# A change to a kernel

A Trainium2 kernel in raw Bass. Each change is traced through the code before it is run; then its result is given, and at the end why.

## The inputs

From the reference program:

~~~python
D_MODEL = 1024
BATCH = 1
SEQ = 512
DEPTH = 1
HEAD_DIM = 64
ATTN_GROUPS = ((128, 1), (512, 4), (2048, 16))
HEADS_PER_GROUP = 4
N_ATTN_HEADS = HEADS_PER_GROUP * len(ATTN_GROUPS)
ATTN_WIDTH = N_ATTN_HEADS * HEAD_DIM
BLK = 128
ROPE_THETA = 10000.0
SGU_CHUNK = 128
SGU_GROUPS = 12
SGU_GROUP_DIM = 64
SGU_WIDTH = SGU_GROUPS * SGU_GROUP_DIM
IN_WIDTH = 3 * ATTN_WIDTH + 2 * SGU_WIDTH + 2 * D_MODEL
SPLITS = (ATTN_WIDTH, 2 * ATTN_WIDTH, 3 * ATTN_WIDTH, 3 * ATTN_WIDTH + 2 * SGU_WIDTH, 3 * ATTN_WIDTH + 2 * SGU_WIDTH + D_MODEL)
N_EXPERTS = 32
TOP_K = 4
D_EXPERT = D_MODEL
SWIGLU_LIMIT = 7.0
SWIGLU_ALPHA = 1.702
MOE_BLOCK = 128
EPS = 1e-6
NEG_INF = -1e30
kernel_name = "hybrid_dilated_attn_sgu_moe"
_drawn_inputs = setup_inputs
def setup_inputs(seed: int = 0) -> dict:
    key = jax.random.key(seed)
    ks = jax.random.split(key, 20)
    f32 = jnp.float32
    nrm = lambda k, shape, scale: jax.random.normal(k, shape, f32) * scale
    x = jax.random.normal(ks[0], (BATCH, SEQ, D_MODEL), f32)
    offset = jax.random.randint(ks[1], (BATCH, 1), 0, 1024, dtype=jnp.int32)
    positions = offset + jnp.arange(SEQ, dtype=jnp.int32)[None, :]
    return {
        "x": x,
        "positions": positions,
        "norm1_g": 1.0 + nrm(ks[2], (DEPTH, D_MODEL), 0.02),
        "w_in": nrm(ks[3], (DEPTH, D_MODEL, IN_WIDTH), D_MODEL ** -0.5),
        "q_norm_g": 1.0 + nrm(ks[4], (DEPTH, HEAD_DIM), 0.02),
        "k_norm_g": 1.0 + nrm(ks[5], (DEPTH, HEAD_DIM), 0.02),
        "sgu_ln_g": 1.0 + nrm(ks[6], (DEPTH, SGU_WIDTH), 0.02),
        "sgu_ln_b": nrm(ks[7], (DEPTH, SGU_WIDTH), 0.02),
        "w_spatial": nrm(ks[8], (DEPTH, SGU_GROUPS, SGU_CHUNK, SGU_CHUNK), SGU_CHUNK ** -0.5),
        "b_spatial": 1.0 + nrm(ks[9], (DEPTH, SGU_GROUPS, SGU_CHUNK), 0.1),
        "w_branch_a": nrm(ks[10], (DEPTH, ATTN_WIDTH, D_MODEL), ATTN_WIDTH ** -0.5),
        "w_branch_b": nrm(ks[11], (DEPTH, SGU_WIDTH, D_MODEL), SGU_WIDTH ** -0.5),
        "w_out": nrm(ks[12], (DEPTH, D_MODEL, D_MODEL), D_MODEL ** -0.5),
        "norm2_g": 1.0 + nrm(ks[13], (DEPTH, D_MODEL), 0.02),
        "w_router": nrm(ks[14], (DEPTH, D_MODEL, N_EXPERTS), D_MODEL ** -0.5),
        "b_router": nrm(ks[15], (DEPTH, N_EXPERTS), 0.01),
        "w_gate_up": nrm(ks[16], (DEPTH, N_EXPERTS, D_MODEL, 2 * D_EXPERT), D_MODEL ** -0.5),
        "b_gate_up": nrm(ks[17], (DEPTH, N_EXPERTS, 2 * D_EXPERT), 0.01),
        "w_down": nrm(ks[18], (DEPTH, N_EXPERTS, D_EXPERT, D_MODEL), D_EXPERT ** -0.5),
        "b_down": nrm(ks[19], (DEPTH, N_EXPERTS, D_MODEL), 0.01),
    }
def setup_inputs(seed=0):
    import zlib
    import numpy as np
    out = dict(_drawn_inputs(seed))
    spreads = {}
    factors = {'q_norm_g': 5.157, 'k_norm_g': 7.281, 'b_gate_up': 8.0, 'b_down': 8.0, 'sgu_ln_b': 3.037}
    for name, (base, spread) in spreads.items():
        noise = np.random.default_rng([zlib.crc32(name.encode()), seed]).standard_normal(out[name].shape)
        drawn = base * np.exp(spread * noise) if base else spread * noise
        out[name] = __import__('jax').numpy.asarray(drawn.astype(out[name].dtype))
    for name, factor in factors.items():
        out[name] = (out[name] * factor).astype(out[name].dtype)
    return out
~~~

## The kernel

This version passes the check below. Parts that the changes do not touch are left out, as marked.

~~~python
from contextlib import ExitStack
import numpy as np
import concourse.bass as bass
from concourse import mybir
P = 128
F32 = mybir.dt.float32
F32R = mybir.dt.float32r
I32 = mybir.dt.int32
U32 = mybir.dt.uint32
ALU = mybir.AluOpType
ACT = mybir.ActivationFunctionType
AX_X = mybir.AxisListType.X
WIDTHS = (64, 96, 128)
# ... lines 14 to 30 left out
    def __init__(self, eng, sem, before=0):
        self.eng, self.sem, self.before, self.n = eng, sem, before, 0
# ... lines 33 to 36 left out
def hybrid_layer(nc, x, positions, norm1_g, w_in, q_norm_g, k_norm_g, sgu_ln_g, sgu_ln_b, w_spatial,
                 b_spatial, w_branch_a, w_branch_b, w_out, norm2_g, w_router, b_router, w_gate_up,
                 b_gate_up, w_down, b_down, out):
    _, T, D = x.shape
    TT = T // P
    KD = D // P
    HD = q_norm_g.shape[1]
    HALF = HD // 2
    AW = w_branch_a.shape[1]
    KA = AW // P
    HEADS = AW // HD
    GROUPS = 3
    HPG = HEADS // GROUPS
    GW = HPG * HD
    SG = w_spatial.shape[1]
    SW = SG * HD
# ... lines 53 to 56 left out
    CW = 256
    PAIRS = D // CW
# ... lines 59 to 61 left out
    SCALE = float(HD) ** -0.5
    LIMIT, ALPHA = 7.0, 1.702
    COL_V = 3 * AW + SW
    COL_U = 3 * AW
    COL_GA = 3 * AW + 2 * SW
    COL_GB = COL_GA + D
# ... lines 68 to 70 left out
    with ExitStack() as ctx:
        def sb(name, shape, dt=F32):
            return ctx.enter_context(nc.sbuf_tensor(name, shape, dt))
        def sem(name):
            return ctx.enter_context(nc.semaphore(name))
        SLOT = 2 * F
        WORK = 20480
        with ExitStack() as parts:
            def part(name, tiles, width):
                return parts.enter_context(nc.sbuf_tensor(name, [P, tiles, width], F32R))
            merged_high = part("merged_high", KD, T)
            buf_h1 = part("buf_h1", KD, CW)
            attn_high = part("attn_high", KA, T)
            buf_h2 = part("buf_h2", KD, CW)
            buf_h3 = part("buf_h3", KD, CW)
            sgu_high = part("sgu_high", KA, T)
            buf_s = [part(f"buf_s{s}", KD, CW) for s in range(4)]
            h_high = part("h_high", KD, T)
            h_low = part("h_low", KD, T)
            merged_low = part("merged_low", KD, T)
            buf_h0 = part("buf_h0", KD, CW)
            attn_low = part("attn_low", KA, T)
            sgu_low = part("sgu_low", KA, T)
        ring = sb("ring", [P, RING, SLOT])
        flat = ring[:, :, :].rearrange("p s n -> p (s n)")
        qk = flat[:, 0:2 * TT * AW].rearrange("p (k t n) -> p k t n", k=2, t=TT)
        at = 2 * TT * AW
        vtok = flat[:, at:at + TT * AW].rearrange("p (t n) -> p t n", t=TT)
        at += TT * AW
        utok = flat[:, at:at + TT * SW].rearrange("p (t n) -> p t n", t=TT)
        at += TT * SW
        ztok = flat[:, at:at + TT * SW].rearrange("p (t n) -> p t n", t=TT)
        assert at + TT * SW <= 8 * SLOT
        xr = flat[:, 0:TT * D].rearrange("p (t n) -> p t n", t=TT)
        trig = flat[:, TT * D:TT * D + 4 * 8 * HALF].rearrange("p (a u c) -> p a u c", a=4, c=HALF)
        at_h2 = KD * T + CH + KA * T
# ... lines 107 to 121 stand in the diff
        wsp_raw = work[:, o_a:o_a + SG * P].rearrange("p (g s) -> p g s", g=SG)
        bsp_raw = work[0:SG, o_a + SG * P:o_a + SG * P + P]
        lnb = work[:, o_s:o_s + 2 * SW].rearrange("p (a n) -> p a n", a=2)
        hf = work[:, o_a:o_a + TT * D].rearrange("p (t n) -> p t n", t=TT)
        hfT = work[:, o_h:o_h + KD * T].rearrange("p (k t) -> p k t", k=KD)
        xgT = work[:, o_qk:o_qk + KD * P].rearrange("p (k c) -> p k c", k=KD)
        yrow = work[:, o_qk + D:o_qk + 2 * D]
        xg_tok = work[:, o_qk + 4 * D:o_qk + 5 * D]
        gu_tok = work[:, o_qk + 2 * D:o_qk + 4 * D].rearrange("p (b n) -> p b n", b=4)
        bsum = work[:, o_h:o_h + TT * D].rearrange("p (t n) -> p t n", t=TT)
        gate = work[:, o_h:o_h + D].rearrange("p (k c) -> p k c", k=KF)
# ... lines 133 to 143 left out
        sc = sb("sc", [P, 2, 1024])
# ... lines 145 to 147 left out
        ident = sb("ident", [P, P])
        upper = sb("upper", [P, P])
        ones = sb("ones", [P, P])
        wspT = sb("wspT", [P, SG, P])
# ... lines 152 to 159 left out
        pick = sb("pick", [HPG, 2, P])
        bsp = sb("bsp", [P, SG])
# ... lines 162 to 206 left out
        bank = ctx.enter_context(nc.psum_tensor("bank", [P, 8, 512], F32))
        y_acc = nc.dram_tensor("y_acc", [T + P, D], F32, kind="Internal").ap()
        hf_rows = nc.dram_tensor("hf_rows", [T + P, D], F32, kind="Internal").ap()
        y_halves = y_acc.rearrange("t (h n) -> (t h) n", h=2)
        s_x, s_g1, s_small, s_g2, s_bdn = (
            sem("x_loaded"), sem("g1_loaded"), sem("small_loaded"), sem("g2_loaded"), sem("bdn_loaded"))
        psum_clear, trig_ready, trig_done = sem("psum_clear"), sem("trig_ready"), sem("trig_done")
# ... lines 214 to 220 stand in the diff
        dve_step, act_step, pool_step = sem("dve_step"), sem("act_step"), sem("pool_step")
        dve_moe = sem("dve_moe_step")
        rms_sum, rms_var, rms_root, xr_ready = sem("rms_sum"), sem("rms_var"), sem("rms_root"), sem("xr_ready")
        setup_t, setup_e = sem("setup_transposed"), sem("setup_evacuated")
        hT_t, hT_e = sem("hT_transposed"), sem("hT_evacuated")
        proj_done, proj_read = sem("proj_done"), sem("proj_read")
# ... lines 227 to 229 left out
        score_done, max_done, prob_done = sem("score_done"), sem("max_done"), sem("prob_done")
        pt_t, pt_e, o_done, o_read = sem("probT_done"), sem("probT_evacuated"), sem("o_done"), sem("o_read")
        ztok_ready, utok_ready, ln_var, ln_root, ln_done = (
            sem("z_gelu"), sem("u_gelu"), sem("ln_var"), sem("ln_root"), sem("ln_done"))
        ml_t, ml_e, gexp_in, gexp, wrow_ready = sem("ml_t"), sem("ml_e"), sem("gexp_in"), sem("gexp"), sem("wrow_ready")
        mix_done, mix_read = sem("mix_done"), sem("mix_read")
        spread_done, spread_read = sem("spread_done"), sem("spread_read")
        sgu_t, sgu_e = sem("sgu_transposed"), sem("sgu_evacuated")
        gate_done, gate_read, y_done, y_read = sem("gate_done"), sem("gate_read"), sem("branch_done"), sem("branch_read")
        part_b, merged = sem("part_b"), sem("merged")
# ... lines 240 to 278 left out
        CONSTS = 5
# ... lines 280 to 286 left out
        def heads(ap, width):
            return ap[:, 0:HPG * width].rearrange("p (h w) -> p h w", h=HPG)
# ... lines 289 to 292 left out
        def chunk_src(n):
            if n < 9:
                return w_in, n * CW, KD
            if n < 12:
                return w_in, COL_V + (n - 9) * CW, KD
            if n < 15:
# ... lines 299 to 310 stand in the diff
        def high_at(n):
            return n % 3 if n < 9 else (n - 9) % 2 if n < 15 else 3 + (n - 15) % 4
        def k_tiles(n):
# ... lines 314 to 316 left out
        def low(n):
            return low_mem[raw_at(n)][:, 0:k_tiles(n), :]
        def high(n):
            return high_mem[high_at(n)][:, 0:k_tiles(n), :]
        def chunk_used(n):
            if n < 15:
                return proj_done, TT * (n + 1)
            if n < 15 + 4 * PAIRS:
                i, part = divmod(n - 15, 4)
                return (gate_done, y_done)[part // 2], 4 * i + 2 * (part % 2) + 2
            return out_done, OUT_ORDER.index((TT - 1, n - 15 - 4 * PAIRS)) + 1
        chunk_turn = [sum(raw_at(m) == raw_at(n) for m in range(n + 1)) for n in range(CHUNKS)]
        def split_high(eng, n, loaded=None):
            eng.wait_ge(s_chunk[raw_at(n)], 16 * chunk_turn[n] if loaded is None else loaded)
            eng.copy(high(n), raw(n)).then_inc(high_made, 1)
        def split_low(eng, n, made=None):
            eng.wait_ge(high_made, n + 1 if made is None else made)
            eng.tensor_tensor(low(n), raw(n), high(n).bitcast(F32), ALU.subtract).then_inc(low_made, 1)
        @block.sync
        def _(sp):
            for t in range(TT):
                sp.dma_start(xs[:, t, :], x[0, t * P:(t + 1) * P, :]).then_inc(s_x, 16)
            last = {}
            for n in range(CHUNKS):
                w, c, k = chunk_src(n)
                at = raw_at(n)
                if at in last:
                    sp.wait_ge(*chunk_used(last[at]))
# ... lines 345 to 358 left out
            branches, outs = (y_done, 4 * PAIRS), [chunk_used(CHUNKS - PAIRS + c) for c in range(PAIRS)]
# ... lines 360 to 364 left out
            sp.wait_ge(y_read, 4 + 4 * PAIRS)
# ... lines 366 to 395 left out
        def _(pool):
            step = Steps(pool, pool_step)
            pool.sem_inc(rows_free, 1)
            pool.sem_inc(merged, 1)
            step(pool.memset(ident[:, :], 0.0))
            pool.affine_select(out=ident[:, :], in_=ident[:, :], compare_op=ALU.not_equal, fill=1.0, base=0,
                               pattern=[[-1, P]], channel_multiplier=1).then_inc(consts, 1)
# ... lines 403 to 407 left out
            ins.then_inc(consts, 1)
# ... lines 409 to 421 left out
            pool.iota(pcol[:, 1:2], pattern=[[1, 1]], base=T + 1, channel_multiplier=1,
                      allow_small_or_imprecise_dtypes=True).then_inc(consts, 1)
            step(pool.memset(pick[:, :, :], 1.0))
            pool.affine_select(out=pick[:, :, :].rearrange("p i (a d) -> p i a d", a=2),
                               in_=pick[:, :, :].rearrange("p i (a d) -> p i a d", a=2),
                               compare_op=ALU.is_equal, fill=0.0, base=0,
                               pattern=[[-1, 2], [-2, 2], [0, HD]], channel_multiplier=1).then_inc(consts, 1)
# ... lines 429 to 431 left out
            pool.affine_select(out=wsp_raw, in_=wsp_raw, compare_op=ALU.is_ge, fill=0.0, base=0,
                               pattern=[[0, SG], [-1, P]], channel_multiplier=1).then_inc(consts, 1)
            split_low(pool, 2)
            for kind in range(2):
                for n in range(3 * kind + 3, 3 * kind + 6):
                    split_low(pool, n)
                for t in range(TT):
                    pool.wait_ge(scaled, kind * TT + t + 1)
                    v = qk[:, kind, t, :].rearrange("p (h d) -> p h d", d=HD)
                    pool.tensor_tensor(v, v, qkg[:, kind, :].unsqueeze(1).to_broadcast([P, HEADS, HD]),
                                       ALU.mult).then_inc(gained, 1)
            for n in range(9, 15):
                split_low(pool, n)
            for t in range(TT):
# ... lines 446 to 456 stand in the diff
                    pool.tensor_tensor(m, m, pt[:, jj * T:jj * T + T], ALU.add).then_inc(merged, 1)
                for jj in range(2):
                    pool.wait_ge(merged_split, 2 * i + jj + 1)
                    m = mergedT[:, bass.ds(2 * i + jj, 1), :].rearrange("p a t -> p (a t)")
# ... lines 461 to 467 stand in the diff
                      allow_small_or_imprecise_dtypes=True)
            pool.iota(slots_twice, pattern=[[0, 2], [1, HW]], base=0, channel_multiplier=0,
                      allow_small_or_imprecise_dtypes=True)
# ... lines 471 to 474 left out
            def gather(cls):
                rows = slice(0, WIDTHS[cls])
                pool.indirect_dma_start(xg_tok[rows, :], None, hf_rows,
                                        bass.IndirectOffsetOnAxis(ap=idx_next[rows, 0:1], axis=0)
# ... lines 479 to 482 left out
            pool.sem_inc(gather_turn, 1)
# ... lines 484 to 487 left out
            with pool.Fori(0, items) as i:
# ... lines 489 to 491 left out
                pool.sem_inc(gather_turn, 1)
# ... lines 493 to 495 left out
                pool.sem_inc(add_turn, 1)
# ... lines 497 to 504 left out
                pool.sem_inc(rows_free, 1)
        @block.scalar
        def _(ae):
            ae.sem_inc(yrow_ready, 1)
            ae.dma_start(g1[:, :], norm1_g[0].rearrange("(k p) -> p k", p=P),
                         allow_slow_non_contiguous=True).then_inc(s_g1, 16)
            for dst, src in smalls:
                ae.dma_start(dst, src, allow_slow_non_contiguous=True).then_inc(s_small, 16)
# ... lines 513 to 521 left out
            for k in range(KD):
                ae.wait_ge(hT_t, k + 1)
                ae.activation(h_high[:, k, :], bank[:, k % 4, :], ACT.Copy, scale=g1[:, k:k + 1]).then_inc(hT_high, 1)
            ae.sem_inc(proj_read, 2)
            for kind in range(3):
                for g in range(GROUPS):
                    for t in range(TT):
                        n = kind * 12 + g * TT + t
                        ae.wait_ge(proj_done, n + 1)
                        dst = (qk[:, kind] if kind < 2 else vtok)[:, t, g * GW:(g + 1) * GW]
                        ae.copy(dst, bank[:, n % 2, 0:CW]).then_inc(proj_read, 1)
# ... lines 533 to 538 left out
                if kind < 2:
                    ae.wait_ge(proj_read, 2 + 12 * (kind + 1))
                    for t in range(TT):
# ... lines 542 to 544 left out
                        ae.activation(sc[:, m % 2, 0:AW], qk[:, kind, t, :], ACT.Square).then_inc(sq_done, 1)
                    ae.wait_ge(hvar, kind + 1)
                    ae.activation(hss[:, kind], hss[:, kind], ACT.Sqrt).then_inc(hroot, 1)
            for b in range(SETUP):
                ae.wait_ge(setup_t, b + 1)
                src = bank[:, 4 + b % 4, :]
# ... lines 551 to 565 left out
            for s in range(SLOTS):
                if s < 12:
                    ae.wait_ge(pair_t, s + 1)
                    g, r = divmod(s, 4)
                    ae.copy(qkT[:, (r // 2) * KA + 2 * g + r % 2, :], bank[:, 6, :]).then_inc(pair_e, 1)
                if s < 24:
                    ae.wait_ge(proj_done, 36 + s + 1)
                    c, t = divmod(s, TT)
                    dst = ztok if c < 3 else utok
                    ae.copy(dst[:, t, (c % 3) * CW:(c % 3 + 1) * CW], bank[:, s % 2, 0:CW]).then_inc(proj_read, 1)
                    if t == 1 and 0 < c < 5:
                        split_high(ae, 10 + c)
                if s % 2 == 1 and 5 <= s < 29:
                    exps((s - 5) // 2)
                if s == 12 or s == 24:
                    half, ready = (ztok, ztok_ready) if s == 12 else (utok, utok_ready)
# ... lines 582 to 628 stand in the diff
                    ae.wait_ge(y_read, 4 + 4 * PAIRS)
                else:
                    ae.wait_ge(rms2_sum, t)
# ... lines 632 to 648 left out
            ae.activation(ge, ge, ACT.Exp).then_inc(topexp, 1)
            ae.wait_ge(gatesT_t, 1)
            ae.copy(gatesT, bank[0:E, 7, :]).then_inc(gatesT_e, 1)
            for t in range(TT):
                ae.wait_ge(bsum_done, t + 1)
                b = 2 * (t % 2)
                ae.copy(bsum[:, t, :], bank[:, b:b + 2, :].rearrange("p a n -> p (a n)")).then_inc(bsum_read, 1)
# ... lines 656 to 663 left out
            with ae.Fori(0, items) as i:
                cls = ae.value_load(meta_i[0:1, bass.ds(i + 2 * MI, 1)], min_val=0, max_val=2)
                def gates_part(N):
                    for h in range(2):
                        ae.wait_ge(gu_done, 2 * i + h + 1)
                        ae.copy(gu_tok[:, h, :], bank[:, h, :]).then_inc(gu_out_a, 1)
                        ae.wait_ge(gated, 2 * i + h + 1)
                        ae.activation(sg[:, 4 * h:4 * h + 4, 0:N], gate[:, 4 * h:4 * h + 4, 0:N], ACT.Sigmoid,
                                      scale=ALPHA).then_inc(sig_done, 1)
# ... lines 673 to 675 left out
                def scale_rows(dst, src):
# ... lines 677 to 679 left out
                    ae.activation(dst, src, ACT.Copy, scale=slot_now[:, 1:2]).then_inc(yrow_ready, 1)
# ... lines 681 to 685 left out
        def _(ve):
# ... lines 687 to 691 left out
            ve.tensor_scalar(rs[:, :], ss[:, :], 1.0 / D, EPS, ALU.mult, ALU.add).then_inc(rms_var, 1)
            ve.wait_ge(rms_root, 1)
            step(ve.reciprocal(rs[:, :], rs[:, :]))
            for t in range(TT):
                ve.tensor_scalar(xr[:, t, :], xs[:, t, :], rs[:, t:t + 1], None, ALU.mult).then_inc(xr_ready, 1)
# ... lines 697 to 701 left out
            ve.wait_ge(consts, 3)
# ... lines 703 to 705 left out
            ve.wait_ge(consts, 2)
# ... lines 707 to 711 left out
            for which, dst in ((0, trig[:, 2]), (1, trig[:, 3])):
# ... lines 713 to 715 left out
                src = ang
                for part in TWO_PI:
                    step(ve.scalar_tensor_tensor(out=dst, in0=n_t, scalar=-part, in1=src, op0=ALU.mult, op1=ALU.add))
                    src = dst
                step(ve.tensor_scalar(dst, dst, 0.5 * float(np.pi) * which, PI_IN, ALU.add, ALU.min))
                step(ve.tensor_scalar(dst, dst, -PI_IN, None, ALU.max))
            ve.sem_inc(trig_ready, 1)
            ve.wait_ge(trig_done, 2)
            for kind in range(2):
# ... lines 725 to 733 left out
                ve.tensor_scalar(hss[:, kind], hss[:, kind], 1.0 / HD, EPS, ALU.mult, ALU.add).then_inc(hvar, 1)
                ve.wait_ge(hroot, kind + 1)
                step(ve.reciprocal(hss[:, kind], hss[:, kind]))
                for t in range(TT):
                    ve.tensor_tensor(q4(t), q4(t), hss[:, kind, t, :].unsqueeze(2).to_broadcast([P, HEADS, HD]),
                                     ALU.mult).then_inc(scaled, 1)
                for t in range(TT):
# ... lines 741 to 753 left out
                    ve.sem_inc(roped, 1)
            def mask_max(u):
                W = unit_width(u)
                ve.wait_ge(score_done, u + 1)
# ... lines 758 to 762 left out
                step(ve.tensor_reduce(mstat[:, u, :], heads(sc[:, u % 2, :], W), AX_X, ALU.max))
                ve.tensor_scalar(nmstat[:, u, :], mstat[:, u, :], -SCALE, None, ALU.mult).then_inc(max_done, 1)
            def read_pt(u):
                ve.wait_ge(pt_t, u + 1)
                ve.wait_ge(o_done, u)
                n = HPG * unit_width(u)
                ve.tensor_copy(pt[:, 0:n], bank[:, 4:6, :].rearrange("p a n -> p (a n)")[:, 0:n]).then_inc(pt_e, 1)
            def read_o(u):
                g, j = divmod(u, 4)
                ve.wait_ge(o_done, u + 1)
# ... lines 773 to 778 stand in the diff
                if s % 2 == 1 and 7 <= s < 31:
# ... lines 780 to 785 stand in the diff
                        ve.bn_stats(bn[:, t, 0, :], ztok[:, t, 0:SW // 2])
                        step(ve.bn_stats(bn[:, t, 1, :], ztok[:, t, SW // 2:SW]))
                        step(ve.bn_aggr(mv[:, t, :], bn[:, t, :, :]))
                        ve.tensor_scalar(mv[:, t, 1:2], mv[:, t, 1:2], EPS, None, ALU.add).then_inc(ln_var, 1)
                if s == 18:
                    ve.wait_ge(ln_root, 1)
                    step(ve.reciprocal(mv[:, :, 1], mv[:, :, 1]))
# ... lines 793 to 844 stand in the diff
                ve.wait_ge(out_done, n + 1)
                v = xs[:, t, c * CW:(c + 1) * CW]
                ve.tensor_tensor(v, v, bank[:, n % 2, 0:CW], ALU.add).then_inc(out_read, 1)
            def norm_var(t):
                ve.wait_ge(rms2_sum, t + 1)
                ve.tensor_scalar(rs[:, t:t + 1], ss[:, t:t + 1], 1.0 / D, EPS, ALU.mult, ALU.add).then_inc(rms2_var, 1)
            def norm_hf(t):
                ve.wait_ge(rms2_root, t + 1)
                step(ve.reciprocal(rs[:, t:t + 1], rs[:, t:t + 1]))
                ve.scalar_tensor_tensor(out=hf[:, t, :], in0=xs[:, t, :], scalar=rs[:, t:t + 1], in1=g2b,
                                        op0=ALU.mult, op1=ALU.mult).then_inc(hf_ready, 1)
            norms = {x1_at[0] + 2: (norm_var, 0), x1_at[0] + 3: (norm_hf, 0), x1_at[0] + 4: (norm_var, 1),
                     x1_at[0] + 5: (norm_hf, 1), x1_at[2] + 1: (norm_var, 2), x1_at[2] + 2: (norm_hf, 2)}
            for n in range(len(OUT_ORDER)):
# ... lines 859 to 861 left out
                if n in norms:
                    part, t = norms[n]
# ... lines 864 to 874 left out
            ve.tensor_tensor(ge, top[:, :, 0:TOPK], top[:, :, 0:1].to_broadcast([P, TT, TOPK]),
                             ALU.subtract).then_inc(topd, 1)
# ... lines 877 to 950 left out
            with ve.Fori(0, items) as i:
# ... lines 952 to 967 left out
                def add_bias(dst, b, cls, bias):
                    src = bank[:, b, :].rearrange("p (k c) -> p k c", k=4)
                    if cls == 0:
                        b, src = 3, bank[:, 2 + b % 2, :].rearrange("p (k a c) -> p k a c", k=4, a=2)[:, :, b // 2, :]
# ... lines 972 to 976 left out
                    if b == 1:
                        rest = slice(0, 3, 2)
                        split = "p k (c w) -> p k c w"
# ... lines 980 to 997 left out
                def experts_part(cls):
                    step_v.n = n_steps
                    if cls == 0:
                        ve.scalar_tensor_tensor(out=idx[:, :], in0=row_f, scalar=2.0, in1=pcol[:, 2:3],
                                                op0=ALU.mult, op1=ALU.add).then_inc(now_ready, 1)
                        ve.sem_inc(gu_out_b, 2)
# ... lines 1004 to 1013 left out
        def _(pe):
            pe.wait_ge(psum_clear, 1)
            pe.wait_ge(consts, 1)
# ... lines 1017 to 1024 left out
            def three_passes(out_ap, high_a, low_a, high_b, low_b, first, last):
                pe.matmul(out_ap, high_a, high_b, start=first, stop=False)
                pe.matmul(out_ap, high_a, low_b, start=False, stop=False)
                return pe.matmul(out_ap, low_a, high_b, start=False, stop=last)
            def project(out_bank, group, t, n):
                wh, wl = high(n), low(n)
# ... lines 1031 to 1035 left out
            with pe.Fori(0, 3) as kind:
                for g in range(GROUPS):
                    pe.wait_ge(low_made, 3 * kind + g + 1)
                    for t in range(TT):
                        n = g * TT + t
                        pe.wait_ge(proj_read, 12 * kind + n + 1)
                        project(n % 2, g, t, g).then_inc(proj_done, 1)
            pe.wait_ge(consts, CONSTS)
            pe.wait_ge(s_small, 16 * SMALL)
            for b in range(SETUP):
                if b >= 4:
                    pe.wait_ge(setup_e, b - 3)
                for a in range(4):
                    dst = bank[:, 4 + b % 4, :]
# ... lines 1050 to 1068 left out
            def scores(u):
# ... lines 1070 to 1079 left out
                ins.then_inc(score_done, 1)
            def transpose_p(u):
# ... lines 1082 to 1084 left out
                dst = bank[:, 4:6, :].rearrange("p a n -> p (a n)")
# ... lines 1086 to 1102 left out
            for s in range(SLOTS):
                if s < 24:
                    c, t = divmod(s, TT)
                    if t == 0:
                        pe.wait_ge(low_made, 9 + c + 1)
                    pe.wait_ge(proj_read, 36 + s + 1)
# ... lines 1109 to 1112 left out
                if s % 2 == 1 and 5 <= s < 29:
                    scores((s - 5) // 2)
                if s % 2 == 1 and 7 <= s < 31:
# ... lines 1116 to 1165 stand in the diff
                pe.wait_ge(low_made, m + 1)
                if n >= 2:
                    pe.wait_ge(out_read, n - 1)
# ... lines 1169 to 1175 stand in the diff
            def transpose_hf(t):
                pe.wait_ge(hf_ready, t + 1)
                if t >= 2:
                    pe.wait_ge(hf_e, t - 1)
                for k in range(KD):
                    ins = pe.transpose(bank[:, 2 + 4 * (t % 2) + k // 4, (k % 4) * P:(k % 4 + 1) * P],
                                       hf[:, t, k * P:(k + 1) * P], ident[:, :])
# ... lines 1183 to 1190 left out
            for n in range(len(OUT_ORDER)):
                out_product(n)
                if n in router:
                    part, t = router[n]
# ... lines 1195 to 1340 left out
~~~

## The check

Each version is built for the chip and then run in the instruction-level simulator with its race detector on. The run must end, and the outputs must be finite and agree with the reference within bounds. A version can fail by a data race, a semaphore race, a deadlock, NaN or inf, wrong values, a read of memory that it has not written, or a refusal by the build. The simulator fills memory that was never written with NaN and refuses most reads of bytes that still belong to an earlier tile.

## Change 1, to the kernel above

~~~diff
--- before.py
+++ after.py
@@ -107,15 +107,13 @@
         raw_mem = [flat[:, (8 + s) * SLOT:(9 + s) * SLOT] for s in range(4)] + [flat[:, at_h2:at_h2 + CH]]
         low_mem = buf_s + [buf_h2]
         high_mem = [buf_s[2], buf_s[3], buf_h3, buf_h0, buf_h1, buf_h2, buf_h3]
-        mlrow = flat[0:HPG, 0:6 * T].rearrange("p (a g t) -> p a g t", a=2, g=GROUPS)
-        wrow = flat[0:HPG, 6 * T:9 * T].rearrange("p (g t) -> p g t", g=GROUPS)
-        mrow = flat[0:HPG, 9 * T:10 * T]
-        drow = flat[0:HPG, 10 * T:11 * T]
         work = sb("work", [P, WORK])
         o_x, o_h, o_qk, o_a, o_s = 0, 4096, 8192, 14336, 17408
         xs = work[:, o_x:o_x + TT * D].rearrange("p (t n) -> p t n", t=TT)
         qkT = work[:, o_qk:o_qk + 12 * T].rearrange("p (k t) -> p k t", k=12)
         mergedT = work[:, o_qk:o_qk + KD * T].rearrange("p (k t) -> p k t", k=KD)
+        rows = work[0:HPG, o_qk:o_qk + 8 * T].rearrange("p (r t) -> p r t", t=T)
+        mrows, lrows, mrow, drow = rows[:, 0:GROUPS], rows[:, GROUPS:2 * GROUPS], rows[:, 6], rows[:, 7]
         attnT = work[:, o_a:o_a + KA * T].rearrange("p (k t) -> p k t", k=KA)
         bias_raw = work[0:E, o_qk:o_qk + 2 * F]
         bdn = work[0:E, o_qk + (KD * T) + D:o_qk + (KD * T) + 2 * D]
@@ -214,7 +212,7 @@
         consts2, ln_scaled = sem("moe_consts_made"), sem("ln_scaled")
         s_chunk = [sem(f"chunk_loaded{s}") for s in range(5)]
         high_made, low_made = sem("chunk_high_made"), sem("chunk_low_made")
-        attn_rest = sem("attn_low")
+        attn_rest, last_split, last_rest, last_merged = sem("attn_low"), sem("last_merged_high"), sem("last_merged_low"), sem("last_merged")
         hT_high, attn_split, sgu_split, merged_split, merged_rest = (
             sem("hT_high"), sem("attn_high"), sem("sgu_high"), sem("merged_high"), sem("merged_low"))
         consts = sem("consts_made")
@@ -299,12 +297,14 @@
                 return w_in, COL_U + (n - 12) * CW, KD
             if n < 15 + 4 * PAIRS:
                 i, s = divmod(n - 15, 4)
-                w, c, k = [(w_in, COL_GA, KD), (w_in, COL_GB, KD), (w_branch_a, 0, KA), (w_branch_b, 0, KA)][s]
+                w, c, k = [(w_in, COL_GB, KD), (w_in, COL_GA, KD), (w_branch_b, 0, KA), (w_branch_a, 0, KA)][s]
                 return w, c + i * CW, k
             return w_out, (n - 15 - 4 * PAIRS) * CW, KD
         CHUNKS = 15 + 5 * PAIRS
         OUT_ORDER = [(t, c) for t in (0, 1) for c in range(PAIRS - 1)] + [(0, PAIRS - 1), (1, PAIRS - 1)]
         OUT_ORDER += [(t, c) for t in (2, 3) for c in range(PAIRS)]
+        BANK_OF = (0, 1, 2, 3, 6, 7)
+        SPREAD_BANK = (2, 3, 6, 7, 2, 3)
         x1_at = [OUT_ORDER.index((t, PAIRS - 1)) for t in range(TT)]
         def raw_at(n):
             return (0, 1, 4)[n % 3] if n < 9 else (n - 9) % 2 if n < 15 else (n - 15) % 4
@@ -446,11 +446,15 @@
                 pool.wait_ge(ln_scaled, t + 1)
                 step(pool.tensor_tensor(ztok[:, t, :], ztok[:, t, :], lnb[:, 0, :], ALU.mult))
                 pool.tensor_tensor(ztok[:, t, :], ztok[:, t, :], lnb[:, 1, :], ALU.add).then_inc(ln_done, 1)
-            split_low(pool, 15)
-            split_low(pool, 16)
-            with pool.Fori(0, PAIRS) as i:
-                for part in (2, 3, 0, 1):
-                    split_low(pool, 15 + part, 4 * i + 16 + part + (4 if part < 2 else 0))
+            for n in range(15, 19):
+                split_low(pool, n)
+            for k in range(KA):
+                pool.wait_ge(attn_split, k + 1)
+                pool.tensor_tensor(attn_low[:, k, :], attnT[:, k, :], attn_high[:, k, :].bitcast(F32),
+                                   ALU.subtract).then_inc(attn_rest, 1)
+            with pool.Fori(0, PAIRS - 1) as i:
+                for part in range(3):
+                    split_low(pool, 19 + part, 4 * i + 20 + part)
                 for jj in range(2):
                     pool.wait_ge(part_b, 2 * i + jj + 1)
                     m = mergedT[:, bass.ds(2 * i + jj, 1), :].rearrange("p a t -> p (a t)")
@@ -461,7 +465,8 @@
                     m_high = merged_high[:, bass.ds(2 * i + jj, 1), :].rearrange("p a t -> p (a t)")
                     m_low = merged_low[:, bass.ds(2 * i + jj, 1), :].rearrange("p a t -> p (a t)")
                     pool.tensor_tensor(m_low, m, m_high.bitcast(F32), ALU.subtract).then_inc(merged_rest, 1)
-            for n in (17 + 4 * PAIRS, 18 + 4 * PAIRS):
+                split_low(pool, 22, 4 * i + 23)
+            for n in range(15 + 4 * PAIRS, CHUNKS):
                 split_low(pool, n)
             pool.wait_ge(out_done, 1)
             pool.iota(slots_iota, pattern=[[1, T]], base=0, channel_multiplier=0,
@@ -582,47 +587,57 @@
                     ae.wait_ge(proj_read, 2 + 36 + s)
                     for t in range(TT):
                         ae.activation(half[:, t, :], half[:, t, :], ACT.Gelu).then_inc(ready, 1)
+                if s == 29:
+                    ae.wait_ge(score_done, 12)
+                    split_high(ae, 15)
+                if s == 30:
+                    split_high(ae, 16)
                 if s == 16:
                     ae.wait_ge(ln_var, TT)
                     ae.activation(mv[:, :, 1], mv[:, :, 1], ACT.Sqrt).then_inc(ln_root, 1)
             for a in range(2):
                 for g in range(GROUPS):
                     ae.wait_ge(ml_t, 3 * a + g + 1)
-                    src, dst = bank[0:HPG, 2 + 3 * a + g, :], mlrow[:, a, g, :]
+                    src, dst = bank[0:HPG, 2 + 3 * a + g, :], rows[:, 3 * a + g]
                     if g > 0:
                         dst = dst.rearrange("p (m s) -> p s m", s=4)
                         src = src.rearrange("p (s m) -> p s m", s=4)
                     ae.copy(dst, src).then_inc(ml_e, 1)
-            ae.wait_ge(score_done, 12)
-            split_high(ae, 15)
-            ae.wait_ge(gexp_in, 1)
-            ae.activation(wrow, wrow, ACT.Exp, scale=SCALE).then_inc(gexp, 1)
             for k in range(KA):
                 ae.wait_ge(sgu_t, k + 1)
-                ae.copy(sgu_high[:, k, :], bank[:, 2 + k, :]).then_inc(sgu_split, 1)
-            split_high(ae, 16)
+                ae.copy(sgu_high[:, k, :], bank[:, BANK_OF[k], :]).then_inc(sgu_split, 1)
+            split_high(ae, 17)
+            split_high(ae, 18)
+            ae.wait_ge(gexp_in, 1)
+            ae.activation(mrows, mrows, ACT.Exp, scale=SCALE).then_inc(gexp, 1)
+            def gate_sigmoid(n, part, jj):
+                ae.wait_ge(gate_done, n + 1)
+                ae.activation(sc[:, part, jj * T:jj * T + T], bank[:, 4 * jj + part, :], ACT.Sigmoid).then_inc(gate_read, 1)
+            for n in range(4):
+                gate_sigmoid(n, n // 2, n % 2)
             for k in range(KA):
                 ae.wait_ge(spread_read, k + 1)
                 ae.copy(attn_high[:, k, :], attnT[:, k, :]).then_inc(attn_split, 1)
-            ae.sem_inc(gate_read, 4)
-            with ae.Fori(0, PAIRS) as i:
-                for ab in range(2):
-                    for jj in range(2):
-                        n = 4 * i + 2 * ab + jj
-                        ae.wait_ge(gate_done, n + 1)
-                        ae.wait_ge(y_read, n + 1)
-                        ae.activation(sc[:, ab, jj * T:jj * T + T], bank[:, 4 * jj + ab, :],
-                                      ACT.Sigmoid).then_inc(gate_read, 1)
-                        part = 2 + jj if ab == 0 else jj
-                        turns = chunk_turn[15 + part] + (1 if ab else 0)
-                        split_high(ae, 15 + part, 16 * (i + turns))
+            def split_pair(i, split, done):
+                def chunk(part):
+                    split_high(ae, 19 + part, 16 * (i + chunk_turn[19 + part]))
+                chunk(0)
+                chunk(1)
+                chunk(2)
                 for jj in range(2):
-                    ae.wait_ge(merged, 2 * i + jj + 2)
+                    ae.wait_ge(done, 2 * i + jj + 2 if done is merged else jj + 1)
                     m = mergedT[:, bass.ds(2 * i + jj, 1), :].rearrange("p a t -> p (a t)")
                     m_high = merged_high[:, bass.ds(2 * i + jj, 1), :].rearrange("p a t -> p (a t)")
-                    ae.copy(m_high, m).then_inc(merged_split, 1)
-            for n in (17 + 4 * PAIRS, 18 + 4 * PAIRS):
-                split_high(ae, n)
+                    ae.copy(m_high, m).then_inc(split, 1)
+                chunk(3)
+            with ae.Fori(0, PAIRS - 1) as i:
+                split_pair(i, merged_split, merged)
+                for part in range(2):
+                    for jj in range(2):
+                        n = 4 * i + 4 + 2 * part + jj
+                        ae.wait_ge(y_read, n + 1)
+                        gate_sigmoid(n, part, jj)
+            split_pair(PAIRS - 1, last_split, last_merged)
             def norm_square(t):
                 ae.wait_ge(out_read, x1_at[t] + 1)
                 if t == 0:
@@ -773,6 +788,11 @@
                 for i in range(2):
                     ins = ve.tensor_copy(order_cols(attnT[:, 2 * g + i, :], g, j), bank[:, 7, i * P:(i + 1) * P])
                 ins.then_inc(o_read, 1)
+            def mix(g):
+                ve.wait_ge(mix_done, g + 1)
+                u_g = utok[:, :, g * HD:(g + 1) * HD]
+                ve.scalar_tensor_tensor(out=u_g, in0=bank[:, g % 2, 0:TT * HD].rearrange("p (t d) -> p t d", t=TT),
+                                        scalar=bsp[:, g:g + 1], in1=u_g, op0=ALU.add, op1=ALU.mult).then_inc(mix_read, 1)
             for s in range(SLOTS):
                 if s % 2 == 1 and 5 <= s < 29:
                     mask_max((s - 5) // 2)
@@ -780,6 +800,11 @@
                     read_pt((s - 7) // 2)
                 if s % 2 == 0 and 8 <= s < 31:
                     read_o((s - 8) // 2)
+                if s >= 25:
+                    if s == 25:
+                        ve.wait_ge(utok_ready, TT)
+                    for g in (2 * s - 50, 2 * s - 49):
+                        mix(g)
                 if s == 14:
                     for t in range(TT):
                         ve.wait_ge(ztok_ready, t + 1)
@@ -793,52 +818,52 @@
                     for t in range(TT):
                         ve.tensor_scalar(ztok[:, t, :], ztok[:, t, :], mv[:, t, 0:1], mv[:, t, 1:2],
                                          ALU.subtract, ALU.mult).then_inc(ln_scaled, 1)
-            ve.wait_ge(utok_ready, TT)
-            for g in range(SG):
-                ve.wait_ge(mix_done, g + 1)
-                u_g = utok[:, :, g * HD:(g + 1) * HD]
-                ve.scalar_tensor_tensor(out=u_g, in0=bank[:, g % 2, 0:TT * HD].rearrange("p (t d) -> p t d", t=TT),
-                                        scalar=bsp[:, g:g + 1], in1=u_g, op0=ALU.add, op1=ALU.mult).then_inc(mix_read, 1)
+            for k in range(KA):
+                ve.wait_ge(sgu_split, k + 1)
+                ve.tensor_tensor(sgu_low[:, k, :], bank[:, BANK_OF[k], :], sgu_high[:, k, :].bitcast(F32),
+                                 ALU.subtract).then_inc(sgu_e, 1)
             ve.wait_ge(ml_e, 6)
-            mr, lr = mlrow[:, 0], mlrow[:, 1]
-            step(ve.tensor_tensor(mrow, mr[:, 0, :], mr[:, 1, :], ALU.max))
-            step(ve.tensor_tensor(mrow, mrow, mr[:, 2, :], ALU.max))
-            ve.tensor_tensor(wrow, mr, mrow.unsqueeze(1).to_broadcast([HPG, GROUPS, T]), ALU.subtract).then_inc(gexp_in, 1)
+            step(ve.tensor_tensor(mrow, mrows[:, 0, :], mrows[:, 1, :], ALU.max))
+            step(ve.tensor_tensor(mrow, mrow, mrows[:, 2, :], ALU.max))
+            ve.tensor_tensor(mrows, mrows, mrow.unsqueeze(1).to_broadcast([HPG, GROUPS, T]), ALU.subtract).then_inc(gexp_in, 1)
             ve.wait_ge(gexp, 1)
-            step(ve.tensor_tensor(lr, lr, wrow, ALU.mult))
-            step(ve.tensor_tensor(drow, lr[:, 0, :], lr[:, 1, :], ALU.add))
-            step(ve.tensor_tensor(drow, drow, lr[:, 2, :], ALU.add))
+            step(ve.tensor_tensor(lrows, lrows, mrows, ALU.mult))
+            step(ve.tensor_tensor(drow, lrows[:, 0, :], lrows[:, 1, :], ALU.add))
+            step(ve.tensor_tensor(drow, drow, lrows[:, 2, :], ALU.add))
             step(ve.reciprocal(drow, drow))
-            ve.tensor_tensor(wrow, wrow, drow.unsqueeze(1).to_broadcast([HPG, GROUPS, T]), ALU.mult).then_inc(wrow_ready, 1)
+            ve.tensor_tensor(mrows, mrows, drow.unsqueeze(1).to_broadcast([HPG, GROUPS, T]), ALU.mult).then_inc(wrow_ready, 1)
             for k in range(KA):
                 ve.wait_ge(spread_done, k + 1)
-                ve.tensor_tensor(attnT[:, k, :], attnT[:, k, :], bank[:, 2 + k, :], ALU.mult).then_inc(spread_read, 1)
+                ve.tensor_tensor(attnT[:, k, :], attnT[:, k, :], bank[:, SPREAD_BANK[k], :], ALU.mult).then_inc(spread_read, 1)
             ve.sem_inc(y_read, 4)
-            for k in range(KA):
-                ve.wait_ge(sgu_split, k + 1)
-                ve.tensor_tensor(sgu_low[:, k, :], bank[:, 2 + k, :], sgu_high[:, k, :].bitcast(F32),
-                                 ALU.subtract).then_inc(sgu_e, 1)
-            for k in range(KA):
-                ve.wait_ge(attn_split, k + 1)
-                ins = ve.tensor_tensor(attn_low[:, k, :], attnT[:, k, :], attn_high[:, k, :].bitcast(F32), ALU.subtract)
-            ins.then_inc(attn_rest, 1)
-            with ve.Fori(0, PAIRS) as i:
+            def merge_pair(i, last):
                 for ab in range(2):
                     for jj in range(2):
                         n = 4 * i + 2 * ab + jj
                         ve.wait_ge(y_done, n + 1)
-                        ve.wait_ge(gate_read, n + 1 + 4)
+                        ve.wait_ge(gate_read, n + 1)
+                        m = mergedT[:, bass.ds(2 * i + jj, 1), :].rearrange("p a t -> p (a t)")
                         if ab == 0:
-                            dst = mergedT[:, bass.ds(2 * i + jj, 1), :].rearrange("p a t -> p (a t)")
+                            dst = m
                         else:
                             dst = pt[:, jj * T:jj * T + T]
                             ve.wait_ge(merged, 2 * i + 1)
-                        step_ins = ve.tensor_tensor(dst, bank[:, 4 * jj + 2 + ab, :], sc[:, ab, jj * T:jj * T + T],
-                                                    ALU.mult)
-                        step_ins.then_inc(y_read, 1)
+                        ve.tensor_tensor(dst, bank[:, 4 * jj + 2 + ab, :], sc[:, ab, jj * T:jj * T + T],
+                                         ALU.mult).then_inc(y_read, 1)
                         if ab == 1:
                             ve.wait_ge(y_read, n + 1 + 4)
-                            ve.sem_inc(part_b, 1)
+                            if last:
+                                ve.tensor_tensor(m, m, dst, ALU.add).then_inc(last_merged, 1)
+                            else:
+                                ve.sem_inc(part_b, 1)
+            with ve.Fori(0, PAIRS - 1) as i:
+                merge_pair(i, False)
+            merge_pair(PAIRS - 1, True)
+            for jj in range(2):
+                ve.wait_ge(last_split, jj + 1)
+                k = 2 * (PAIRS - 1) + jj
+                ve.tensor_tensor(merged_low[:, k, :], mergedT[:, k, :], merged_high[:, k, :].bitcast(F32),
+                                 ALU.subtract).then_inc(last_rest, 1)
             ve.wait_ge(s_x, 16 * 2 * TT)
             def add_out(n):
                 t, c = OUT_ORDER[n]
@@ -1116,50 +1141,65 @@
                     transpose_p((s - 7) // 2)
                 if s % 2 == 0 and 8 <= s < 31:
                     weighted((s - 8) // 2)
+                if s >= 25:
+                    if s == 25:
+                        pe.wait_ge(ln_done, TT)
+                        pe.wait_ge(proj_read, 62)
+                    for g in (2 * s - 50, 2 * s - 49):
+                        if g >= 2:
+                            pe.wait_ge(mix_read, g - 1)
+                        pe.matmul(bank[:, g % 2, 0:TT * HD].rearrange("p (t d) -> p t d", t=TT), wspT[:, g, :],
+                                  ztok[:, :, g * HD:(g + 1) * HD], start=True, stop=True).then_inc(mix_done, 1)
             pe.wait_ge(o_read, 12)
             for a, stat in enumerate((mstat, lstat)):
                 for g in range(GROUPS):
                     for j in range(4):
                         ins = pe.transpose(bank[0:HPG, 2 + 3 * a + g, j * P:(j + 1) * P], stat[:, 4 * g + j, :], ident[:, :])
                     ins.then_inc(ml_t, 1)
-            pe.wait_ge(ln_done, TT)
-            pe.wait_ge(proj_read, 62)
-            for g in range(SG):
-                if g >= 2:
-                    pe.wait_ge(mix_read, g - 1)
-                pe.matmul(bank[:, g % 2, 0:TT * HD].rearrange("p (t d) -> p t d", t=TT), wspT[:, g, :],
-                          ztok[:, :, g * HD:(g + 1) * HD], start=True, stop=True).then_inc(mix_done, 1)
-            pe.wait_ge(ml_e, 6)
-            pe.wait_ge(wrow_ready, 1)
-            pe.wait_ge(consts, CONSTS)
-            for k in range(KA):
-                g, i = divmod(k, 2)
-                pe.matmul(bank[:, 2 + k, :], pick[:, i, :], wrow[:, g, :], start=True, stop=True).then_inc(spread_done, 1)
             pe.wait_ge(mix_read, SG)
             for k in range(KA):
-                pe.wait_ge(spread_read, k + 1)
+                if k >= 2:
+                    pe.wait_ge(ml_e, BANK_OF[k] - 1)
                 for t in range(TT):
-                    ins = pe.transpose(bank[:, 2 + k, t * P:(t + 1) * P], utok[:, t, k * P:(k + 1) * P], ident[:, :])
+                    ins = pe.transpose(bank[:, BANK_OF[k], t * P:(t + 1) * P], utok[:, t, k * P:(k + 1) * P], ident[:, :])
                 ins.then_inc(sgu_t, 1)
-            pe.wait_ge(sgu_e, KA)
-            with pe.Fori(0, PAIRS) as i:
-                for part in range(4):
-                    wh, wl = high(15 + part), low(15 + part)
-                    pe.wait_ge(low_made, 4 * i + 16 + part)
-                    if part == 2:
-                        pe.wait_ge(attn_rest, 1)
+            def part_product(i, part, jj, free, count):
+                wh, wl = high(15 + part), low(15 + part)
+                pe.wait_ge(low_made, 4 * i + 16 + part)
+                xh, xl, kt = ((h_high, h_low, KD) if part < 2 else (sgu_high, sgu_low, KA) if part == 2 else
+                              (attn_high, attn_low, KA))
+                pe.wait_ge(free, count)
+                cols = slice(jj * P, (jj + 1) * P)
+                for k in range(kt):
+                    ins = three_passes(bank[:, 4 * jj + part, :], wh[:, k, cols], wl[:, k, cols],
+                                       xh[:, k, :], xl[:, k, :], k == 0, k == kt - 1)
+                ins.then_inc(gate_done if part < 2 else y_done, 1)
+            part_product(0, 0, 0, sgu_e, 1)
+            part_product(0, 0, 1, ml_e, 6)
+            part_product(0, 1, 0, sgu_e, 2)
+            part_product(0, 1, 1, sgu_e, KA)
+            pe.wait_ge(wrow_ready, 1)
+            for k in range(KA):
+                if k >= 4:
+                    pe.wait_ge(spread_read, k - 3)
+                g, i = divmod(k, 2)
+                pe.matmul(bank[:, SPREAD_BANK[k], :], pick[:, i, :], mrows[:, g, :], start=True, stop=True
+                          ).then_inc(spread_done, 1)
+            pe.wait_ge(spread_read, KA)
+            def branches(i):
+                for part in (2, 3):
+                    if part == 3:
+                        pe.wait_ge(attn_rest, KA)
                     for jj in range(2):
-                        free = gate_read if part < 2 else y_read
-                        xh, xl, kt = ((h_high, h_low, KD) if part < 2 else (attn_high, attn_low, KA) if part == 2 else
-                                      (sgu_high, sgu_low, KA))
-                        pe.wait_ge(free, 4 * i + 2 * (part % 2) + jj + 1)
-                        cols = slice(jj * P, (jj + 1) * P)
-                        for k in range(kt):
-                            ins = three_passes(bank[:, 4 * jj + part, :], wh[:, k, cols], wl[:, k, cols],
-                                               xh[:, k, :], xl[:, k, :], k == 0, k == kt - 1)
-                        ins.then_inc(gate_done if part < 2 else y_done, 1)
+                        part_product(i, part, jj, y_read, 4 * i + 2 * (part - 2) + jj + 1)
+            with pe.Fori(0, PAIRS - 1) as i:
+                branches(i)
+                for part in range(2):
+                    for jj in range(2):
+                        part_product(i + 1, part, jj, gate_read, 4 * i + 2 * part + jj + 1)
+            branches(PAIRS - 1)
             pe.wait_ge(merged_rest, 2 * PAIRS - 2)
-            pe.wait_ge(gate_read, 4 + 4 * PAIRS)
+            pe.wait_ge(gate_read, 4 * PAIRS)
             def out_product(n):
                 t, c = OUT_ORDER[n]
                 m = 15 + 4 * PAIRS + c
@@ -1169,7 +1209,7 @@
                 tokens = slice(t * P, (t + 1) * P)
                 for k in range(KD):
                     if n == 0 and k == KD - 2:
-                        pe.wait_ge(merged_rest, 2 * PAIRS)
+                        pe.wait_ge(last_rest, 2)
                     ins = three_passes(bank[:, n % 2, 0:CW], merged_high[:, k, tokens], merged_low[:, k, tokens],
                                        high(m)[:, k, :], low(m)[:, k, :], k == 0, k == KD - 1)
                 ins.then_inc(out_done, 1)
~~~

### Trace

1. Hunks in order.
   - Views: `mlrow`/`wrow`/`mrow`/`drow` leave `flat`. `rows` is now `work[0:4, o_qk:o_qk+4096]`.
   - New semaphores: `last_split`, `last_rest`, `last_merged`.
   - `chunk_src`: each four-chunk set becomes GB, GA, branch b, branch a.
   - New bank tables `BANK_OF` and `SPREAD_BANK`.
   - Pool: splits 15..18, makes `attn_low`, loops PAIRS-1 times, then splits 31..34.
   - Scalar: splits 15 and 16 inside the slots, then 17 and 18; first gates peeled; `split_pair`.
   - Vector: `mix` inside the slots, `sgu_low` earlier, `merge_pair` with a last pair that adds itself.
   - Tensor: mix inside the slots, `part_product`, `branches`, and a wait on `last_rest` before k = 6.

2. Layout. `parts` closes before `ring` is allocated, and `at_h2 = KD*T + CH + KA*T` = 9216 words matches buf_h2 if CH is 2048, so `flat` lies over the parts. Word offsets:
   - merged_high 0, h1 4096, attn_high 6144, h2 9216, h3 11264, sgu_high 13312, buf_s 16384, h_high 24576, h_low 28672, merged_low 32768, h0 36864.
   - Over them: qk 0..6144, vtok 6144..9216, utok 9216..12288, ztok 12288..15360.

3. Does `rows` hit live `qkT` or `mergedT`? The `ml_t` transposes follow `pe.wait_ge(o_read, 12)`, so the scores have read `qkT`. The first `mergedT` write waits `y_done` 1, issued after `pe.wait_ge(spread_read, KA)`, when `mrows` has been read. This is ordered both ways.

4. Early splits. `split_high(16)` at s = 30 writes h1 over k of `qk`, whose pair transposes ended with `pair_t` 12, awaited by the same engine. h2 (chunk 17) lies over utok and h3 (chunk 18) over utok and ztok; both are written after `sgu_t` 6, which follows every mix and every transpose of utok. The DMA waits for the first use of raw slots 2 and 3 are left out.

5. Mix in slots. For s = 25..30, g = 0..11, which is SG. Banks 0 and 1 are free by `proj_read` 62 = 2+36+24. Tensor at s = 26 does weighted(9), then g = 2 with `mix_read` 1; Vector at s = 26 does read_o(9), then mix(2). At s = 27 scores(11) precedes the mixes, and mask_max(11) precedes mix(4). The two orders agree, so no cycle arises.

6. Banks. sgu k = 2, 3, 4, 5 wait for `ml_e` 1, 2, 5, 6 on banks 2, 3, 6, 7, and the copies are made in bank order 2..7, so the counts fit. Gate products: bank 0 waits `sgu_e` 1, bank 4 `ml_e` 6, bank 1 `sgu_e` 2, bank 5 `sgu_e` 6. The spread reuses banks 2 and 3 after `spread_read` 1 and 2. `pick` is covered by the earlier `consts` wait. The skill's PSUM page asks for guarding by bank and quadrant; these counts do that.

7. Merge loop. At i = 0 Vector has y_read 4, then 5 after its first product; the sigmoid with n = 4 waits for 5. The last trip i = 2 has n = 12..15 waiting for 13..16. `part_product(i+1, ...)` waits for `gate_read` 4i+1..4i+4. The `pt` reuse waits for `merged` 2i+1; the Pool's initial 1 plus 6 gives 7 at i = 3. Pool splits 19..21, adds twice, then splits 22; Scalar does chunks 0, 1, 2, two merged copies, then chunk 3. These agree. Totals: `merged_rest` 6, `gate_read` 16, `y_read` 20, `last_rest` 2. No deadlock is seen. Branch b pairs with GB in `sc[:, 0]` and branch a with GA in `sc[:, 1]`.

8. The last pair's chunks. Pool's tail runs `for n in range(15 + 4 * PAIRS, CHUNKS)`: 31, 32, 33, 34, all `w_out` with KD = 8 tiles. Scalar reaches them by `split_pair(PAIRS - 1, ...)`, whose line is `split_high(ae, 19 + part, 16 * (i + chunk_turn[19 + part]))`. At i = 3, part 2 passes n = 21 and part 3 passes n = 22. The semaphore counts are right for chunks 33 and 34. Is the shape?

9. `high(n)` is `high_mem[high_at(n)][:, 0:k_tiles(n), :]`. The body of `k_tiles` is left out, but `chunk_src(21)` is branch b with KA = 6 and `chunk_src(22)` is branch a with KA = 6. Taking its name and its use as the tile count, only tiles 0..5 are copied. The removed code split `17 + 4 * PAIRS` and `18 + 4 * PAIRS` under their own numbers, with 8 tiles; that is lost. Parts 0 and 1 (19, 20) have KD, so 31 and 32 are whole.

10. What do tiles 6 and 7 hold? In h2 that is words 10752..11264, old utok; in h3 it is 12800..13312, old ztok. Loop trips wrote only 6 tiles there. These bytes are finite and written, with no unordered access, so NaN does not follow.

11. The effect: `split_low(33)` computes low = raw minus stale S over 8 tiles, so high + low is still near raw. But the split relies on high being a rounded copy and low a small remainder. Now S was never rounded to F32R, low has the size of S (about 1 against weights of about 0.03), and `three_passes` drops low_a * low_b, no longer negligible. Columns 512..1023 of the out projection, over k = 6 and 7 (256 terms), carry reduced-precision errors of order 1e-3 or a little less. That feeds the norm and the router's top 4 of 32 over 512 tokens, where close logits can swap an expert and change a whole row. The Trainium skill does not say how coarse F32R is; the size is an estimate.

12. Ranking. Semaphores and banks trace clean on the printed lines. The one fault is the six-tile high split of chunks 33 and 34, present on every schedule. Its results are finite, and high + low partly cancels the damage, so a pass stays possible under loose bounds. Should it fail, wrong values is the likely form.

Verdict before the run: it gives wrong values (chance of passing: 36 in 100).

### Result

The version read memory that it had not written, or went out of bounds.

~~~text
RuntimeError: Attempt to read data for sbuf tensor buf_h2 (id: 9) accessed memory that's potentially conflicting with
  - ring (line 73, 
~~~

## Trying a fix

Steps 8 to 10 name this fault. `buf_h2` is chunk 33's `high`; its unsplit tiles 6 and 7 still hold bytes written through `ring`, which the simulator refuses, finite or not. The message is cut. Chunk 34 slips likewise; the repair must give both their own shape.

~~~diff
--- before.py
+++ after.py
@@ -621,5 +621,6 @@
             def split_pair(i, split, done):
                 def chunk(part):
-                    split_high(ae, 19 + part, 16 * (i + chunk_turn[19 + part]))
+                    n = 19 + part if done is merged else 15 + 4 * PAIRS + part
+                    split_high(ae, n, 16 * (i + chunk_turn[19 + part]))
                 chunk(0)
                 chunk(1)
~~~

The last call now splits chunks 31 to 34 under their own numbers, so `buf_h2` and `buf_h3` receive all eight tiles before `split_low` reads them. The slots stay the same, and the load counts still match, since chunk 33 is three turns after chunk 21. The remaining risk is a later fault that the stop hid, such as a left-out load into the work area that relied on the old order of the last pair. Chance of passing: 77 in 100.

The patched version passed the check.

The run confirms that splitting chunks 31 to 34 under their own numbers cures the fault. The changed lines add no wait. The patched version was not run on a chip. The patch gives up no printed overlap or part of the change. Chunk 34's half was not tested alone. That these splits take eight tiles rests on `k_tiles`, whose body is left out; its counts are inferred from `chunk_src`. "Steps 8 to 10 name this fault" is too wide: step 10 locates the stale tiles but does not see that reading them is refused. The forecast's left-out load was a guess, and no such fault showed.

## Why change 1 failed

The check's own rule decides the case: most reads of bytes that still belong to an earlier tile are refused, whatever value they hold. Before the change, the two closing splits wrote chunks 33 and 34 at full width, so all eight tiles had been written under the buffers' own names before the Pool read them. The reader that was stopped is likely `split_low(pool, 33)`; the message names no instruction.

A chip would be harmed too: old activations would stand as the high part, while `three_passes` omits the low-low product. The size of that error was not measured.

The trace in hindsight. Steps 8 and 9 reached the defect. Step 10 stopped short: "These bytes are finite and written, with no unordered access, so NaN does not follow." It had placed words 10752..11264 in old utok, which is written through `ring`, and asked only whether the value was finite and the accesses ordered. The check states that the simulator "refuses most reads of bytes that still belong to an earlier tile", and no write under the name `buf_h2` reached tiles 6 and 7 after utok. That was enough to predict a refused read before the run.

Step 12's "Its results are finite" rests on the same slip: the run stops at the read and gives no results. Steps 11 and 12 weighed an error size that the run never reached, and the chance of a pass rested on it. Step 10 treated h3's tail alike; the patched version mends chunk 34 there too.

To carry over. When a peeled last trip reuses a loop's chunk numbers, compare each chunk's tile count with what the following reader takes; where the uncopied tail was last written under another tensor's name, this checker refuses most such reads before any value matters.
